# A change to a kernel

A Trainium2 kernel in Tile. Each change is traced through the code before it is run; then its result is given, and at the end why.

## The inputs

From the reference program:

~~~python
D_MODEL = 1024
BATCH = 1
SEQ = 512
DEPTH = 2
D_MIX = 1024
M_HEADS = 4
M_HEAD_DIM = 96
M_WIDTH = M_HEADS * M_HEAD_DIM
M_CHUNK = 128
CONV_WIDTH = 4
A_HEADS = 6
A_NOPE = 64
A_ROPE = 32
A_QK_DIM = A_NOPE + A_ROPE
A_V_DIM = 64
A_WIDTH = A_HEADS * A_V_DIM
A_Q_RANK = 256
A_KV_RANK = 128
ROPE_THETA = 10000.0
Q_BLOCK = 128
C_GROUPS = 4
C_GROUP_DIM = 64
C_WIDTH = C_GROUPS * C_GROUP_DIM
C_CHUNK = 128
IN_SIZES = (M_WIDTH, M_WIDTH, M_WIDTH, M_WIDTH, M_HEADS, M_HEADS,
            A_Q_RANK, A_KV_RANK, A_ROPE, C_WIDTH, C_WIDTH)
D_IN = 4 * M_WIDTH + 2 * M_HEADS + A_Q_RANK + A_KV_RANK + A_ROPE + 2 * C_WIDTH
N_GROUPS = 4
EXPERTS_PER_GROUP = 8
N_EXPERTS = N_GROUPS * EXPERTS_PER_GROUP
TOP_K = 2
D_EXPERT = 256
MOE_BLOCK = 256
EPS = 1e-6
D_MIX_2 = D_MODEL
DN_HEADS = 4
DN_DK = 128
DN_DV = 128
DN_CONV = 4
DN_CHUNK = 64
DN_WIDTH = DN_HEADS * DN_DV
DN_KEY_WIDTH = DN_HEADS * DN_DK
GLA_HEADS = 4
GLA_DK = 64
GLA_DV = 128
GLA_GATE_RANK = 16
GLA_TAU = 16.0
def setup_inputs(seed=0):
    out = dict(first_inputs(seed))
    for name, value in second_inputs(seed + 1).items():
        if name != "x":
            out[name + "_2"] = value
    return out
def setup_inputs(seed=0):
    import zlib
    import numpy as np
    out = dict(_drawn_inputs(seed))
    spreads = {}
    factors = {'m_conv_b': 3.524,
     'a_q_norm': 3.674,
     'a_q_head_norm': 4.794,
     'a_k_head_norm': 3.794,
     'c_v_norm': 7.804,
     'mix_out_norm': 2.816,
     'b_group': 8.0,
     'b_expert': 4.661,
     'gla_gate_b_2': 5.212,
     'dn_norm_g_2': 8.0,
     'gla_norm_g_2': 8.0}
    for name, (base, spread) in spreads.items():
        noise = np.random.default_rng([zlib.crc32(name.encode()), seed]).standard_normal(out[name].shape)
        drawn = base * np.exp(spread * noise) if base else spread * noise
        out[name] = jnp.asarray(drawn.astype(out[name].dtype))
    for name, factor in factors.items():
        out[name] = (out[name] * factor).astype(out[name].dtype)
    return out
~~~

## The kernel

This version passes the check below. Parts that the changes do not touch are left out, as marked.

~~~python
import math
from contextlib import ExitStack
import concourse.bass as bass
import concourse.tile as tile
from concourse import mybir
from concourse._compat import with_exitstack
F32 = mybir.dt.float32
F32R = mybir.dt.float32r
BF16 = mybir.dt.bfloat16
I32 = mybir.dt.int32
U8 = mybir.dt.uint8
U32 = mybir.dt.uint32
AF = mybir.ActivationFunctionType
OP = mybir.AluOpType
AX = mybir.AxisListType
PSUM = bass.MemoryType.PSUM
DRAM = bass.MemoryType.DRAM
D = 1024
S = 512
NT = 4
KT = 8
NEG = -1e30
EPS = 1e-6
MH, MD = 4, 96
MW = MH * MD
AH, AQK, AN, AR, AV = 6, 96, 64, 32, 64
AW = AH * AV
# ... lines 28 to 51 stand in the diff
        s += c
        while c:
            o = b % 128
            m = 64 if o % 64 == 0 and c >= 64 else 32
            if o == 0:
                groups.append([])
            groups[-1].append((o, m, p))
            b, c = b + m, c - m
    return [base[p] for p in range(NE)], groups
BASE, GROUPS = _slots()
ALPHA = (2.0 * 2) ** 0.25
def bc(ap, shape):
    return ap.to_broadcast(list(shape))
class Kernel:
    def __init__(self, ctx, tc, a, out, dbg=None):
# ... lines 67 to 69 left out
        self.staged = None
        self.turn = 0
        self.cp = ctx.enter_context(tc.tile_pool(name="const", bufs=1))
        self.ps = ctx.enter_context(tc.tile_pool(name="ps", bufs=1, space=PSUM))
        self.dp = ctx.enter_context(tc.tile_pool(name="dp", bufs=1, space=DRAM))
        self.hp = ctx.enter_context(tc.tile_pool(name="hT", bufs=1))
    def acc(self, p=128, n=512, shape=None, dtype=F32):
        return self.ps.tile(shape or [p, n], dtype, tag="acc", name="acc", bufs=3)
    def mx(self, shape, dtype=F32):
        return self.ps.tile(shape, dtype, tag="mx", name="mx", bufs=5)
    def row_bcast(self, pool, src, n, name, **kw):
        t = pool.tile([128, n], F32, name=name, **kw)
        self.nc.sync.dma_start(out=t, in_=bass.AP(tensor=src.tensor, offset=src.offset, ap=[[0, 128], [1, n]]))
        return t
    def constants_first(self):
        nc, cp = self.nc, self.cp
        self.cos = cp.tile([128, NT, 16], F32, name="cos")
        self.sin = cp.tile([128, NT, 16], F32, name="sin")
        self.ident = cp.tile([128, 128], F32, name="ident")
        self.half = cp.tile([128, 1], F32, name="half")
        self.again = cp.tile([128, 2, KT], F32, name="again")
        with self.tc.tile_pool(name="rope", bufs=1) as tp:
            rows = tp.tile([16, 128], F32, name="arows")
            nc.scalar.dma_start(out=rows, in_=self.a["attn_norm"].rearrange("l (k p) -> (l k) p", p=128))
            self.rope_base(tp)
            ip = tp.tile([128, 128], I32, name="ip")
            nc.gpsimd.iota(ip, pattern=[[1, 128]], base=0, channel_multiplier=-1)
            nc.vector.tensor_scalar(self.ident, ip, 0.0, None, op0=OP.is_equal)
            p = self.mx([128, 16])
            nc.tensor.transpose(p, rows, self.ident[0:16, 0:16])
            nc.vector.tensor_copy(self.again.rearrange("p l k -> p (l k)"), p)
        nc.vector.memset(self.half, -0.5)
    def constants(self):
        nc, cp = self.nc, self.cp
        V = nc.vector
        self.ident_bf = cp.tile([128, 128], BF16, name="ident_bf")
        self.upper = cp.tile([128, 128], F32, name="upper")
        self.supper_bf = cp.tile([128, 128], BF16, name="supper_bf")
        self.ones_bf = cp.tile([128, 128], BF16, name="ones_bf")
        self.ones = cp.tile([128, 128], F32, name="ones")
        self.mask_row = cp.tile([128, 128], BF16, name="mask_row")
# ... lines 111 to 117 stand in the diff
        self.lvl = cp.tile([128, 6, 32], U8, name="lvl")
        self.par = cp.tile([128, 2], F32, name="par")
        self.par8 = cp.tile([128, 2], U8, name="par8")
        with self.tc.tile_pool(name="ctmp", bufs=1) as tp:
            ip = tp.tile([128, 128], I32, name="ip")
            nc.gpsimd.iota(ip, pattern=[[1, 128]], base=0, channel_multiplier=-1)
            V.tensor_scalar(self.upper, ip, 0.0, None, op0=OP.is_ge)
            V.tensor_scalar(self.mask_row, ip, 0.0, NEG, op0=OP.is_gt, op1=OP.mult)
            V.tensor_scalar(self.mask_col, ip, 0.0, NEG, op0=OP.is_lt, op1=OP.mult)
            V.tensor_copy(self.ident_bf, self.ident)
            V.tensor_scalar(self.supper_bf, ip, 0.0, None, op0=OP.is_gt)
            V.memset(self.ones_bf, 1.0)
# ... lines 130 to 137 stand in the diff
            for e in range(NST):
                nc.gpsimd.memset(self.keyc[:, e:e + 1], 65536.0 * (NST - e))
            for p in range(NE):
                b, c = BASE[p]
                nc.gpsimd.memset(self.tab[:, 0, p:p + 1], float(b))
                nc.gpsimd.memset(self.tab[:, 1, p:p + 1], float(c))
            jj = tp.tile([128, 32], I32, name="jj")
            nc.gpsimd.iota(jj, pattern=[[0, 32]], base=0, channel_multiplier=1)
            V.tensor_scalar(jj, jj, 31, None, op0=OP.bitwise_and)
            tt = tp.tile([128, 32], I32, name="tt")
            nc.gpsimd.iota(tt, pattern=[[1, 32]], base=0, channel_multiplier=0)
            xo = tp.tile([128, 32], I32, name="xo")
            V.tensor_tensor(xo, jj, tt, op=OP.bitwise_xor)
            xf = tp.tile([128, 32], F32, name="xf")
            V.tensor_copy(xf, xo)
            up = tp.tile([128, 32], F32, name="up")
            V.tensor_tensor(up, jj, tt, op=OP.is_le)
            V.tensor_scalar(self.par[:, 1:2], jj[:, 0:1], 16.0, None, op0=OP.is_ge)
            V.tensor_scalar(self.par[:, 0:1], jj[:, 0:1], 16.0, None, op0=OP.is_lt)
            V.tensor_copy(self.par8, self.par)
            for i in range(6):
                lo = 0.0 if i == 0 else float(1 << (i - 1))
                hi = 0.0 if i == 0 else float((1 << i) - 1)
                eq = tp.tile([128, 32], F32, name="eq", tag="eq", bufs=2)
                V.tensor_scalar(eq, xf, hi, None, op0=OP.is_le)
                V.scalar_tensor_tensor(eq, xf, lo, eq, op0=OP.is_ge, op1=OP.mult)
                V.tensor_tensor(self.lvl[:, i], eq, up, op=OP.mult)
    def rsqrt(self, pool, src, n, scale, eps, tag):
        nc = self.nc
        if n <= 8:
            t = pool.tile([128, n], F32, name=tag + "_m", tag=tag + "_m")
            nc.vector.tensor_scalar(t, src, scale, eps, op0=OP.mult, op1=OP.add)
# ... lines 170 to 173 left out
        nc.vector.tensor_scalar(v, src, scale, eps, op0=OP.mult, op1=OP.add)
# ... lines 175 to 187 left out
    def transpose_split(self, rows, gain, ks=range(KT)):
        nc = self.nc
        hi, lo = self.split_tiles()
        for k in ks:
            p = self.mx([128, S])
            for t in range(NT):
                nc.tensor.transpose(p[:, t * 128:(t + 1) * 128], rows(t, k), self.ident)
            nc.scalar.activation(hi[:, k], p, AF.Copy, scale=gain(k))
            nc.vector.scalar_tensor_tensor(lo[:, k], p, gain(k), hi[:, k].bitcast(F32), op0=OP.mult, op1=OP.subtract)
        return hi, lo
    def split_tiles(self):
        return [self.hp.tile([128, KT, S], F32R, name="hT" + n, tag="hT" + n, bufs=1) for n in ("_hi", "_lo")]
    def transpose_tile(self, hT, t, rows, diag=None):
# ... lines 201 to 203 left out
        for k in range(0, KT, 4):
            p = self.mx([128, 4, 128])
            for j in range(4):
                r = rows[:, (k + j) * 128:(k + j + 1) * 128]
# ... lines 208 to 211 left out
            nc.scalar.activation(hi[:, k:k + 4, sl], p, AF.Copy)
            nc.vector.tensor_tensor(lo[:, k:k + 4, sl], p, hi[:, k:k + 4, sl].bitcast(F32), op=OP.subtract)
    def stage(self, srcs):
        n = sum(s.shape[1] for s in srcs)
        m = KT if n * KT <= 1024 else 4
        ws = []
        for k in range(0, KT, m):
            w = self.hp.tile([128, m, n], F32, name="st", tag="st", bufs=2)
# ... lines 220 to 224 left out
            ws.append(w)
        return ws
    def load_w(self, srcs, gain=None):
        nc = self.nc
        ws, self.staged = self.staged or self.stage(srcs), None
        m, n = ws[0].shape[1:]
        self.turn = 2 - self.turn
        hi, lo = (self.hp.tile([128, KT, n], F32R, name="w" + nm, tag="w%d" % (self.turn + i), bufs=1)
                  for i, nm in enumerate(("_hi", "_lo")))
        for i, w in enumerate(ws):
            sl = slice(m * i, m * i + m)
            if gain is None:
                nc.scalar.activation(hi[:, sl], w, AF.Copy)
                nc.vector.tensor_tensor(lo[:, sl], w, hi[:, sl].bitcast(F32), op=OP.subtract)
                continue
            for j in range(m):
                k = m * i + j
                nc.scalar.activation(hi[:, k], w[:, j], AF.Copy, scale=gain[:, k:k + 1])
                nc.vector.scalar_tensor_tensor(lo[:, k], w[:, j], gain[:, k:k + 1], hi[:, k].bitcast(F32),
                                               op0=OP.mult, op1=OP.subtract)
        return hi, lo
    def mm3(self, out, lhs, rhs, ks=range(KT)):
# ... lines 247 to 252 left out
    def proj_tok(self, hT, w, t, p, c0=0, c1=None, ks=range(KT)):
# ... lines 254 to 264 left out
    def conv_silu(self, pool, p, m, w, b, out):
        nc = self.nc
        acc = pool.tile([m, S], F32, name="cv_acc", tag="cv_acc", bufs=2)
        if b is None:
            nc.scalar.activation(acc, p, AF.Copy, scale=w(3))
        else:
            nc.scalar.activation(acc, p, AF.Identity, scale=w(3), bias=b)
        for j in range(1, 4):
            nc.vector.scalar_tensor_tensor(acc[:, j:], p[:, :S - j], w(3 - j), acc[:, j:], op0=OP.mult, op1=OP.add)
        th = pool.tile([m, S], F32, name="cv_th", tag="cv_th", bufs=1)
        nc.scalar.activation(th, acc, AF.Tanh)
        nc.vector.scalar_tensor_tensor(out, th, 1.0, acc, op0=OP.add, op1=OP.mult)
    def spill(self, x):
        xd = self.dp.tile([S, D], F32, name="xd", tag="xd", bufs=2)
# ... lines 279 to 285 left out
    def load_x(self, x, src, ts=range(NT)):
        for t in ts:
            self.nc.sync.dma_start(out=x[:, t], in_=src[t * 128:(t + 1) * 128])
    def params(self, tp):
        nc, a, cp = self.nc, self.a, self.cp
        names = (("mix_out_norm", KT), ("a_q_norm", 2), ("a_kv_norm", 1), ("ffn_norm", KT), ("gla_gate_b_2", 2),
                 ("dn_norm_g_2", 1), ("gla_norm_g_2", 1))
        n = 2 * sum(k for _, k in names)
        rows = tp.tile([n, 128], F32, name="prows")
        cols = cp.tile([128, n], F32, name="pcols")
        self.col, i = {}, 0
        for nm, k in names:
            nc.sync.dma_start(out=rows[i:i + 2 * k], in_=a[nm].rearrange("l (k p) -> (l k) p", p=128))
# ... lines 299 to 302 left out
        for src, r in ((a["m_conv_w"].rearrange("l j c -> (l j) c"), 0), (a["m_conv_b"], 8)):
            nc.sync.dma_start(out=mrows[r:r + src.shape[0]], in_=src)
        for i, nm in enumerate(heads):
            nc.sync.dma_start(out=mrows[10 + 2 * i:12 + 2 * i, 0:AQK], in_=a[nm])
        self.gb = cp.tile([128, 2, 8], F32, name="gb")
# ... lines 308 to 310 left out
        nc.tensor.transpose(p, rows, self.ident[0:n, 0:n])
# ... lines 312 to 316 left out
        self.cw = cp.tile([MD, 8, 10], F32, name="cw")
        nc.vector.tensor_scalar(self.cw, p[:, :, 0:10], 0.5, None, op0=OP.mult)
        self.hgc = cp.tile([AQK, 2, 2], F32, name="hgc")
# ... lines 320 to 327 left out
    def mix_layer(self, l, x, xp, xd):
        nc, a, tc = self.nc, self.a, self.tc
        with ExitStack() as st:
# ... lines 331 to 335 left out
            with tc.tile_pool(name=f"hn{l}", bufs=1) as hp:
# ... lines 337 to 344 left out
            if l == 0:
                w0 = self.load_w([w_in[:, 1536:1792]], self.again[:, l])
                self.staged = self.stage([w_in[:, 1792:1960]])
                with tc.tile_pool(name="prm", bufs=1) as tp:
# ... lines 349 to 356 left out
            with ExitStack() as s2:
                lp = s2.enter_context(tc.tile_pool(name=f"ml{l}", bufs=1))
                with ExitStack() as s3:
                    sp = s3.enter_context(tc.tile_pool(name=f"mla{l}", bufs=1))
                    cx = s3.enter_context(tc.tile_pool(name=f"cv{l}", bufs=1))
# ... lines 362 to 365 left out
                    M = self.mlstm_qk(l, mp, lp, cx, hT, w_in)
                with ExitStack() as s3:
                    cp = s3.enter_context(tc.tile_pool(name=f"mlc{l}", bufs=1))
# ... lines 369 to 372 left out
                    sc = self.mlstm_scan(cp, M, y)
# ... lines 374 to 383 left out
            rp = wst.enter_context(tc.tile_pool(name="rt%d" % l, bufs=1, side="right"))
            R = self.router_load(l, rp)
            wp = wst.enter_context(tc.tile_pool(name="wp%d" % l, bufs=1, side="right"))
            rq = st.enter_context(tc.tile_pool(name=f"rq{l}", bufs=1))
# ... lines 388 to 397 left out
            W = {p: self.expert_weights(l, p, wp) for p in range(min(NST, NW - 1))}
# ... lines 399 to 408 left out
    def head_norm(self, pool, src, y, heads, dh, tag, pre=None, gate=None, half=None):
# ... lines 410 to 427 left out
    def gating(self, l, mp, sp, hT, w_in, y):
        nc, a = self.nc, self.a
        ws = sp.tile([128, CG, 128], F32, name="ws")
# ... lines 431 to 527 left out
    def mla_in(self, l, mp, sp, hT, w_in, gt, w0):
# ... lines 529 to 561 left out
        for t in range(NT):
            sl = slice(t * 128, (t + 1) * 128)
            for i in range(2):
# ... lines 565 to 567 left out
                nc.scalar.activation(q[:, t, 3 * i:3 * i + 3].rearrange("p h d -> p (h d)"), p, AF.Copy,
                                     scale=rq[:, t:t + 1])
# ... lines 570 to 695 left out
    def mlstm_scan(self, sp, Mx, y):
# ... lines 697 to 703 left out
        nc.scalar.activation(ab, ab, AF.Exp, scale=-1.0)
# ... lines 705 to 724 left out
        M = sp.tile([4, S], F32, name="Mrow")
        mpv = sp.tile([4, NT + 1], F32, name="mpv")
        nc.vector.memset(mpv, 0.0)
        R = sp.tile([4, 2, S], F32, name="R")
# ... lines 729 to 737 left out
        for c in range(NT):
            nc.vector.scalar_tensor_tensor(bd[:, c], bc(M[:, None, c * 128:(c + 1) * 128], [4, 4, 128]), -1.0,
                                           bc(id4[:, :, None], [4, 4, 128]), op0=OP.mult, op1=OP.mult)
        pr = self.mx([128, 2, NT, 4])
        for i in range(2):
            for c in range(NT):
                nc.tensor.transpose(pr[:, i, c], R[:, i, c * 128:(c + 1) * 128], id4)
        E = sp.tile([128, 2, NT, 4], F32, name="E")
        nc.scalar.activation(E, pr, AF.Exp)
        ar = sp.tile([4, 2, NT], F32, name="ar")
        Ml = M.rearrange("p (c l) -> p c l", c=NT)[:, :, 127]
        nc.vector.tensor_tensor(ar[:, 0], mpv[:, 0:NT], Ml, op=OP.subtract)
# ... lines 750 to 760 left out
        yield
        Ws, Cs = [], [None]
        for c in range(NT):
# ... lines 764 to 767 left out
            W = sp.tile([128, 4, 128], F32, name="W", tag="W", bufs=4)
            for h in range(MH):
                nc.scalar.activation(W[:, h], pd[:, h], AF.Exp, bias=u_col[:, c, h:h + 1])
# ... lines 771 to 773 left out
            nc.vector.scalar_tensor_tensor(W, pS, MD ** -0.5, W, op0=OP.mult, op1=OP.mult)
            Ws.append(W)
            if c < NT - 1:
# ... lines 777 to 780 left out
                nc.scalar.activation(kt, pk, AF.Copy, scale=MD ** -0.5)
# ... lines 782 to 787 left out
                if c == 0:
                    nc.scalar.activation(C, pU, AF.Copy)
# ... lines 790 to 793 left out
                Cs.append(C)
        yield
        for c in range(NT):
# ... lines 797 to 801 left out
            if c:
# ... lines 803 to 805 left out
                for h in range(MH):
                    nc.scalar.activation(num[:, h], pI[:, h], AF.Copy, scale=E[:, 0, c, h:h + 1])
                nc.vector.tensor_tensor(num, pN, num, op=OP.add)
            else:
                nc.scalar.activation(num, pN, AF.Copy)
# ... lines 811 to 813 left out
            nc.vector.tensor_tensor(r, r, E[:, 1, c], op=OP.max)
# ... lines 815 to 820 left out
    def router_load(self, l, rp):
        nc, a = self.nc, self.a
        R = {}
        R["gain"] = gain = rp.tile([128, KT], F32, name="fg")
        nc.gpsimd.dma_start(out=gain, in_=a["ffn_norm"][l].rearrange("(p k) -> p k", k=KT))
        fc = self.col["ffn_norm"][:, l]
        wr = R["wr"] = rp.tile([128, KT, 40], F32, name="wr")
        nc.gpsimd.memset(wr[:, :, 4:8], 0.0)
        nc.gpsimd.dma_start(out=wr[:, :, 0:4], in_=a["w_group"][l].rearrange("(k p) g -> p k g", k=KT),
                            allow_slow_non_contiguous=True)
        nc.gpsimd.dma_start(out=wr[:, :, 8:40], in_=a["w_expert"][l].rearrange("(k p) g -> p k g", k=KT))
        nc.vector.tensor_tensor(wr, wr, bc(fc[:, :, None], [128, KT, 40]), op=OP.mult)
        b = R["b"] = rp.tile([128, 40], F32, name="rb")
        nc.gpsimd.memset(b[:, 4:8], -3e38)
        for src, c, n in ((a["b_group"][l], 0, 4), (a["b_expert"][l], 8, NE)):
            nc.gpsimd.dma_start(out=b[:, c:c + n], in_=bass.AP(tensor=src.tensor, offset=src.offset, ap=[[0, 128], [1, n]]))
# ... lines 837 to 839 left out
        R["E"] = rp.tile([128, 2, NT, NE], BF16, name="E")
        R["Es"] = rp.tile([128, NT, NE], BF16, name="Es")
        R["pc"] = self.mx([128, NE])
        R["pr"] = self.mx([128, NT, NE])
        return R
    def router_tile(self, mp, rp, R, x, t, part):
        nc = self.nc
        V = nc.vector
        ks = range(6) if part == 0 else range(6, KT)
        c0, c1 = 128 * ks[0], 128 * (ks[-1] + 1)
        if part == 0:
            R["xt"] = mp.tile([128, KT, 128], F32, name="rxt", tag="rxt", bufs=2)
            R["ss"] = rp.tile([128, 2], F32, name="rss", tag="rss", bufs=2)
            R["p"] = self.mx([128, 40])
        xt, ss, pl = R["xt"], R["ss"], R["p"]
        for i in range(0, len(ks), 4):
            kk = ks[i:i + 4]
            p = self.mx([128, len(kk), 128])
            for j, k in enumerate(kk):
                nc.tensor.transpose(p[:, j], x[:, t, k * 128:(k + 1) * 128], self.ident)
            if i or part:
                V.tensor_copy(xt[:, kk[0]:kk[-1] + 1], p)
            else:
                nc.scalar.activation(xt[:, kk[0]:kk[-1] + 1], p, AF.Copy)
        sq = mp.tile([128, 768], F32, name="rsq", tag="rsq", bufs=1)
        nc.scalar.activation(sq[:, 0:c1 - c0], x[:, t, c0:c1], AF.Square, accum_out=ss[:, part:part + 1])
        for k in ks:
            nc.tensor.matmul(pl, xt[:, k], R["wr"][:, k], start=(k == 0), stop=(k == KT - 1))
# ... lines 868 to 875 left out
        nc.scalar.activation(R["lg"][:, t], pl, AF.Copy, scale=r)
# ... lines 877 to 883 left out
        V.tensor_scalar(pen, self.iota[:, 0:4], fi[:, 0:1], NEG, op0=OP.not_equal, op1=OP.mult)
# ... lines 885 to 889 left out
        E = R["E"]
        for i in range(2):
            V.tensor_scalar(E[:, i, t], self.iota[:, 0:NE], fi[:, i:i + 1], None, op0=OP.is_equal)
        Es = R["Es"]
        V.tensor_tensor(Es[:, t], E[:, 0, t], E[:, 1, t], op=OP.add)
        for u in range(t):
            nc.tensor.matmul(R["pr"][:, t], self.ones_bf, Es[:, u], start=(u == 0), stop=False)
        nc.tensor.matmul(R["pr"][:, t], self.supper_bf, Es[:, t], start=(t == 0), stop=True)
        nc.tensor.matmul(R["pc"], self.ones_bf, Es[:, t], start=(t == 0), stop=(t == NT - 1))
    def split_rows(self, R, hT, x, t):
        nc = self.nc
        hi, lo = (h[:, :, t * 128:(t + 1) * 128] for h in hT)
        xv = x[:, t].rearrange("p (j k) -> p k j", k=KT)
        r = R["rs"][:, t:t + 1]
        for k in range(0, KT, 4):
            nc.scalar.activation(hi[:, k:k + 4], xv[:, k:k + 4], AF.Copy, scale=r)
            nc.vector.scalar_tensor_tensor(lo[:, k:k + 4], xv[:, k:k + 4], r, hi[:, k:k + 4].bitcast(F32),
                                           op0=OP.mult, op1=OP.subtract)
    def expert_weights(self, l, e, pool=None):
        nc, a = self.nc, self.a
        ws = []
        for i, (nm, k, n) in enumerate((("w1", KT, DE), ("w3", KT, DE), ("w2", 2, D))):
            if pool is None:
                w = self.hp.tile([128, k, n], F32, name=nm, tag="w%d" % i, bufs=1)
            else:
                w = pool.tile([128, k, n], F32, name=nm, tag=nm, bufs=NW - 1)
            if isinstance(e, int):
                nc.sync.dma_start(out=w, in_=a[nm][l, e].rearrange("(p k) f -> p k f", k=k))
            else:
                nc.sync.dma_start(out=w, in_=a[nm][l, bass.ds(e, 1)].rearrange("o (p k) f -> p (o k) f", k=k))
            ws.append(w)
        return ws
    def moe_layer(self, l, x, wp, W, R, hT, nxt=None):
        nc, a, tc = self.nc, self.a, self.tc
        V = nc.vector
        with ExitStack() as st:
            mp = st.enter_context(tc.tile_pool(name=f"moe{l}", bufs=1))
            gain, lg, pen, E, pc, pr = (R[k] for k in ("gain", "lg", "pen", "E", "pc", "pr"))
            hh, hl = hT
            def load(p, e):
# ... lines 930 to 945 stand in the diff
                oh = mp.tile([128, NT, n], F32R, name="oh", tag="oh", bufs=1)
                for t in range(NT):
                    o2 = mp.tile([128, n], F32, name="oh2", tag="oh2", bufs=1)
# ... lines 949 to 960 stand in the diff
                        ts = slice(t * 128, (t + 1) * 128)
                        nc.tensor.matmul(p, hh[:, k, ts], oh[:, t], start=(t == 0), stop=False)
                        nc.tensor.matmul(p, hl[:, k, ts], oh[:, t], start=False, stop=(t == NT - 1))
                    if k % 2:
                        nc.scalar.activation(xt[k], p, AF.Copy, scale=gain[:, k:k + 1])
                    else:
# ... lines 967 to 978 stand in the diff
            own = mp.tile([NE, 4], F32, name="own")
            V.scalar_tensor_tensor(scr, key, 1.0, id32, op0=OP.mult, op1=OP.mult, accum_out=own[:, 0:1])
            V.tensor_scalar(scr, key, own[:, 0:1], 0.0, op0=OP.is_gt, op1=OP.add, accum_out=own[:, 1:2])
            poh = mp.tile([NE, NE], F32, name="poh")
            V.tensor_scalar(poh, self.iota[0:NE, 0:NE], own[:, 1:2], None, op0=OP.is_equal)
            order = mp.tile([1, NE + 1], I32, name="order")
            po = self.mx([1, NE])
            nc.tensor.matmul(po, self.pcol[0:NE], poh, start=True, stop=True)
            V.tensor_copy(order[:, 0:NE], po)
# ... lines 988 to 990 left out
            V.reduce_sum(cb, tb, axis=AX.X)
# ... lines 992 to 995 left out
            ov = mp.tile([128, NT, NE], BF16, name="ov")
            slot = mp.tile([128, 2, NT], F32, name="slot")
            V.tensor_tensor(ov, rank, bc(pb[:, 1:2, :], [128, NT, NE]), op=OP.is_ge)
            V.tensor_tensor(v, rank, bc(pb[:, 0:1, :], [128, NT, NE]), op=OP.add)
            V.scalar_tensor_tensor(v, ov, 1e6, v, op0=OP.mult, op1=OP.add)
            for i in range(2):
                sc = mp.tile([128, NT, NE], F32, name="sc", tag="sc", bufs=1)
                V.tensor_tensor(sc, v, E[:, i], op=OP.mult)
                V.reduce_sum(slot[:, i], sc, axis=AX.X)
            V.scalar_tensor_tensor(scr, cnt, 1.0, id32, op0=OP.mult, op1=OP.mult, accum_out=own[:, 2:3])
            V.tensor_tensor(own[:, 3:4], own[:, 2:3], cb[:, 1:2], op=OP.is_gt)
            pm = self.mx([1, 1])
            nc.tensor.matmul(pm, own[:, 3:4], self.ones[0:NE, 0:1], start=True, stop=True)
            V.tensor_copy(order[:, NE:], pm)
            tv = mp.tile([128, NT, 4], F32, name="tv")
            V.tensor_copy(tv[:, :, 0:1], self.tokv)
            V.tensor_copy(tv[:, :, 1], slot[:, 1])
            pw = mp.tile([128, 2, NT], F32, name="pw")
            self.gate_weights(mp, lg, pen, E, pw)
            V.tensor_copy(tv[:, :, 2:4], pw.rearrange("p i t -> p t i"))
            def table(oh, base, s0, m):
                p = self.mx([m, 4])
                for t in range(NT):
                    nc.tensor.matmul(p, oh[:, t, s0:s0 + m].bitcast(F32), tv[:, t], start=(t == 0), stop=(t == NT - 1))
                f = mp.tile([m, 4], F32, name="tf", tag="tf", bufs=3)
                V.tensor_copy(f, p)
                c = mp.tile([m, 2], F32, name="tc", tag="tc", bufs=2)
                V.tensor_scalar(c[:, 0:1], f[:, 1:2], base, float(s0), op0=OP.subtract, op1=OP.subtract)
                V.tensor_scalar(c[:, 0:1], c[:, 0:1], self.pcol[0:m], None, op0=OP.is_equal)
                ws = mp.tile([m, 1], F32, name="ws", tag="ws", bufs=3)
                V.tensor_scalar(c[:, 1:2], c[:, 0:1], -1.0, 1.0, op0=OP.mult, op1=OP.add)
                V.tensor_tensor(c[:, 1:2], c[:, 1:2], f[:, 2:3], op=OP.mult)
                V.scalar_tensor_tensor(ws, c[:, 0:1], f[:, 3:4], c[:, 1:2], op0=OP.mult, op1=OP.add)
                return f, ws
            def up(xt, s0, segs, m, fill=()):
                fill = iter(fill)
                ph = self.acc(p=m, shape=[m, 2, DE])
                for i in range(2):
                    for k in range(KT):
                        for c, n, w in segs:
                            nc.tensor.matmul(ph[c:c + n, i], xt[k][:, s0 + c:s0 + c + n], w[i][:, k],
                                             start=(k == 0), stop=(k == KT - 1))
                        if k % 2:
                            next(fill, None)
                th = mp.tile([m, DE], F32, name="th", tag="th", bufs=1)
                nc.scalar.activation(th, ph[:, 0], AF.Tanh, scale=0.5)
                V.scalar_tensor_tensor(th, th, 1.0, ph[:, 0], op0=OP.add, op1=OP.mult)
                g = mp.tile([m, 2, 128], F32, name="gg", tag="gg", bufs=1)
                V.scalar_tensor_tensor(g.rearrange("p k j -> p j k"), th.rearrange("p (j k) -> p j k", k=2), 0.5,
                                       ph[:, 1].rearrange("p (j k) -> p j k", k=2), op0=OP.mult, op1=OP.mult)
                return g
            def down(g, segs, m, tok, ws):
                pT = self.mx([128, 2, m])
                for k in range(2):
                    nc.tensor.transpose(pT[:, k], g[:, k], self.ident[0:m, 0:m])
                gT = mp.tile([128, 2, m], F32, name="gT", tag="gT", bufs=1)
                nc.scalar.activation(gT, pT, AF.Copy)
                to = mp.tile([m, 2, 256], F32R, name="to", tag="to", bufs=1)
                for i in range(2):
                    V.tensor_scalar(to[:, i], self.iota[0:m], 256.0 * i, tok, op0=OP.add, op1=OP.is_equal)
                yb = self.hp.tile([m, 2, D], F32R, name="yb", tag="w3", bufs=1)
                for h in range(2):
                    sl = slice(512 * h, 512 * h + 512)
                    py = self.mx([m, 512])
                    for k in range(2):
                        for c, n, w in segs:
                            nc.tensor.matmul(py[c:c + n], gT[:, k, c:c + n], w[2][:, k, sl],
                                             start=(k == 0), stop=(k == 1))
                    nc.scalar.activation(yb[:, 0, sl], py, AF.Copy, scale=ws)
                    V.scalar_tensor_tensor(yb[:, 1, sl], py, ws, yb[:, 0, sl].bitcast(F32), op0=OP.mult, op1=OP.subtract)
                return to.rearrange("p i n -> p (i n)"), yb
            def combine(to, yb):
                for t in range(NT):
                    for h in range(2):
                        sl = slice(512 * h, 512 * h + 512)
                        p = self.acc()
                        for i in range(2):
                            nc.tensor.matmul(p, to[:, t * 128:(t + 1) * 128], yb[:, i, sl], start=(i == 0), stop=(i == 1))
                        V.tensor_tensor(x[:, t, sl], p, x[:, t, sl], op=OP.add)
                        yield
            def loads(segs):
# ... lines 1077 to 1126 stand in the diff
        nc = self.nc
        V = nc.vector
        sh4, sh32 = [128, NT, 4], [128, NT, NE]
        gm = mp.tile([128, NT], F32, name="gm")
        V.reduce_max(gm, lg[:, :, 0:4], axis=AX.X)
        ge = mp.tile(sh4, F32, name="ge")
        V.tensor_tensor(ge, lg[:, :, 0:4], bc(gm[:, :, None], sh4), op=OP.subtract)
        nc.scalar.activation(ge, ge, AF.Exp)
        gs = mp.tile([128, NT], F32, name="gs")
        V.reduce_sum(gs, ge, axis=AX.X)
        V.reciprocal(gs, gs)
        V.scalar_tensor_tensor(ge, pen, 0.0, ge, op0=OP.is_equal, op1=OP.mult)
        gate = mp.tile([128, NT], F32, name="gate")
        V.reduce_sum(gate, ge, axis=AX.X)
        V.tensor_tensor(gate, gate, gs, op=OP.mult)
# ... lines 1142 to 1145 left out
        V.reduce_max(em, le, axis=AX.X)
        V.tensor_tensor(le, le, bc(em[:, :, None], sh32), op=OP.subtract)
        nc.scalar.activation(le, le, AF.Exp)
        for i in range(2):
            t32 = mp.tile(sh32, F32, name="t32", tag="sc", bufs=1)
            V.tensor_tensor(t32, le, E[:, i], op=OP.mult)
            V.reduce_sum(pw[:, i], t32, axis=AX.X)
# ... lines 1153 to 1155 left out
        V.tensor_tensor(pd, pd, gate, op=OP.mult)
        V.tensor_tensor(pw, pw, bc(pd[:, None, :], [128, 2, NT]), op=OP.mult)
    def hybrid_layer(self, l, x, xp, xd):
        nc, a, tc = self.nc, self.a, self.tc
        V = nc.vector
        with ExitStack() as st:
            mp = st.enter_context(tc.tile_pool(name=f"hyb{l}", bufs=1))
# ... lines 1163 to 1174 left out
            sm = mp.tile([24, S], F32, name="sm")
            nc.scalar.activation(sm, p, AF.Copy)
            with ExitStack() as s2:
                dp = s2.enter_context(tc.tile_pool(name=f"dn{l}", bufs=1))
                gp = s2.enter_context(tc.tile_pool(name=f"gla{l}", bufs=1))
                with ExitStack() as s3:
                    lp = s3.enter_context(tc.tile_pool(name=f"gll{l}", bufs=1))
                    G = self.gla_in(l, mp, gp, lp, hT, w_in, sm)
                    cx = s3.enter_context(tc.tile_pool(name=f"cv2{l}", bufs=1))
                    N = self.delta_in(l, mp, dp, cx, hT, w_in, sm)
                    self.gla_levels(lp, gp, G)
                with tc.tile_pool(name=f"dni{l}", bufs=1) as ip:
# ... lines 1187 to 1189 left out
                with tc.tile_pool(name=f"dns{l}", bufs=1) as sp:
# ... lines 1191 to 1203 left out
            with tc.tile_pool(name=f"ln{l}", bufs=1) as lp:
                lg = self.row_bcast(lp, a["ln_g_2"][l], D, "lng")
                lb = self.row_bcast(lp, a["ln_b_2"][l], D, "lnb")
                for c, t, w in self.out_order(a["w_out_2"][l]):
# ... lines 1208 to 1219 left out
                    V.tensor_scalar(x[:, t], x[:, t], mv[:, 0:1], r, op0=OP.subtract, op1=OP.mult)
# ... lines 1221 to 1226 left out
    def silu2(self, pool, p, out, n):
        nc = self.nc
        th = pool.tile([128, n], F32, name="gs_t", tag="gs_t", bufs=2)
        nc.scalar.activation(th, p, AF.Tanh, scale=0.5)
        nc.vector.scalar_tensor_tensor(out, th, 1.0, p, op0=OP.add, op1=OP.mult)
    def gla_in(self, l, mp, op, sp, hT, w_in, sm):
        nc, a = self.nc, self.a
        V = nc.vector
# ... lines 1235 to 1237 left out
        qT = sp.tile([128, 2, S], F32, name="gq")
        kT = sp.tile([128, 2, S], F32, name="gk")
        B = sp.tile([128, 2, S], F32, name="gB")
        lf = sp.tile([128, 2, S], F32, name="glf", tag="ge", bufs=3)
        e = sp.tile([128, 2, S], F32, name="ge", tag="ge", bufs=3)
        for m in range(2):
            p = self.mx([128, S])
# ... lines 1245 to 1247 left out
        nc.scalar.activation(e, e, AF.Exp, scale=-1.0)
        nc.scalar.activation(e, e, AF.Ln, bias=1.0)
        V.scalar_tensor_tensor(lf, lf, 0.0, e, op0=OP.min, op1=OP.subtract)
        for m in range(2):
            for c in range(NT):
                sl = slice(c * 128, (c + 1) * 128)
                V.tensor_tensor_scan(B[:, m, sl], self.ones, lf[:, m, sl], 0.0, op0=OP.mult, op1=OP.add)
        for i, dst in ((1, kT), (0, qT)):
            w = self.load_w([w_in[:, 2056 + 256 * i:2312 + 256 * i]])
            for m in range(2):
                p = self.acc()
                self.proj_feat(hT, w, 128 * m, 128, p)
                nc.scalar.activation(dst[:, m], p, AF.Copy, scale=0.125 if i == 0 else 1.0)
        it = 1.0 / GLA_TAU
        Bl = B.rearrange("p m (c l) -> p (m c) l", l=128)
        eB = op.tile([128, 8], F32, name="geB")
        nc.scalar.activation(eB, Bl[:, :, 127], AF.Exp, scale=it)
        qe = op.tile([128, 2, S], F32, name="gqe")
        nc.scalar.activation(qe, B, AF.Exp, scale=it)
        V.tensor_tensor(qe, qe, qT, op=OP.mult)
        kd = sp.tile([128, 2, S], F32, name="gkd", tag="ge", bufs=3)
        kdv = kd.rearrange("p m (c l) -> p (m c) l", l=128)
        V.tensor_tensor(kdv, bc(Bl[:, :, 127:128], [128, 8, 128]), Bl, op=OP.subtract)
        nc.scalar.activation(kd, kd, AF.Exp, scale=it)
        V.tensor_tensor(kd, kd, kT, op=OP.mult)
        kt = op.tile([128, NT - 1, 2, 128], F32, name="gkt")
        for c in range(NT - 1):
# ... lines 1275 to 1277 left out
            nc.scalar.activation(kt[:, c], p, AF.Copy)
        return dict(qT=qT, kT=kT, B=B, qe=qe, kt=kt, eB=eB)
    def gla_levels(self, sp, op, G):
        nc = self.nc
        V = nc.vector
        qT, kT, B = G["qT"], G["kT"], G["B"]
        it = 1.0 / GLA_TAU
        at = op.tile([128, NT, 4, 128], F32, name="gat")
# ... lines 1286 to 1290 left out
        rows = [slice(0, 64), slice(64, 128)]
        for i in range(8):
# ... lines 1293 to 1295 left out
            else:
                zl = zr = sp.tile([128, 2, S], F32, name="gz", tag="ge", bufs=3)
                Bv = B.rearrange("p m (n u) -> p (m n) u", u=2 * s)
# ... lines 1299 to 1301 left out
                ref = bc(Bv[:, :, s - 1:s], [128, S // s, s])
                V.tensor_tensor(zv[:, :, 0:s], ref, Bv[:, :, 0:s], op=OP.subtract)
                V.tensor_tensor(zv[:, :, s:], Bv[:, :, s:], ref, op=OP.subtract)
                nc.scalar.activation(zl, zl, AF.Exp, scale=it)
# ... lines 1306 to 1309 left out
            for c in range(NT):
                for m in range(2):
                    for g in range(128 // (2 * s) if i > 5 else 4):
                        for r in range(2):
# ... lines 1314 to 1316 left out
                            nc.tensor.matmul(pp[r][o:o + n, c, m], zl[rows[r], m, j0:j0 + n], zr[rows[r], m, t0:t0 + n],
# ... lines 1318 to 1335 left out
        V = nc.vector
# ... lines 1337 to 1352 left out
        V = nc.vector
        qe, kt, eB, at, gv = G["qe"], G["kt"], G["eB"], G["at"], G["gv"]
# ... lines 1355 to 1381 left out
    def delta_in(self, l, mp, dp, cx, hT, w_in, sm):
        nc, a = self.nc, self.a
        V = nc.vector
        cw = dp.tile([128, 12, 4], F32, name="dcw")
        rows = cx.tile([48, 128], F32, name="dcr")
# ... lines 1387 to 1399 left out
        V.tensor_scalar(beta, beta, 0.5, 0.5, op0=OP.mult, op1=OP.add)
# ... lines 1401 to 1407 left out
        nc.scalar.activation(ab, ab, AF.Exp, scale=-1.0)
        nc.scalar.activation(ab, ab, AF.Ln, bias=1.0)
        V.scalar_tensor_tensor(xa, xa, 0.0, ab, op0=OP.max, op1=OP.add)
# ... lines 1411 to 1462 left out
    def delta_prep(self, sp, op, N_):
        nc = self.nc
        V = nc.vector
# ... lines 1466 to 1500 left out
        for j in range(15):
            m, w = 15 - j, j + 1
            tv = tmp[:, 0:m * w].rearrange("p (t n) -> p t n", n=w)
# ... lines 1504 to 1520 left out
    def delta_inverse(self, sp, op, N_):
        nc = self.nc
        V = nc.vector
# ... lines 1524 to 1534 left out
        rows = [slice(32 * b, 32 * b + 32) for b in range(4)]
# ... lines 1536 to 1599 left out
        V = nc.vector
# ... lines 1601 to 1685 left out
    k.staged = k.stage_mix(0)
# ... lines 1687 to 1697 left out
def kernel(**inputs):
# ... lines 1699 to 1710 left out
    for i, (shape, dtype) in enumerate(_OUTS):
        dt = _mybir.dt.from_np(_np.dtype(dtype))
        outs.append(nc.dram_tensor(f"out_{i}_dram", shape, dt, kind="ExternalOutput").ap())
# ... lines 1714 to 1718 left out
~~~

## The check

Each version is built for the chip and then run in the instruction-level simulator with its race detector on. The run must end, and the outputs must be finite and agree with the reference within bounds. A version can fail by a data race, a semaphore race, a deadlock, NaN or inf, wrong values, a read of memory that it has not written, or a refusal by the build. The simulator fills memory that was never written with NaN and refuses most reads of bytes that still belong to an earlier tile. Tile gives a tile its slot at its first write; tiles of one tag take their slots in the order in which the code first writes them, while other ready work may be reordered; a deadlock over slots is found when the kernel is built.

## Change 1, to the kernel above

~~~diff
--- before.py
+++ after.py
@@ -28,24 +28,21 @@
 CG, CD = 4, 64
 NE, DE = 32, 256
 GLA_TAU = 16.0
-NST = 3
+NST = 1
 NW = 5
 BIG, MID, SMALL = 96, 64, 32
-NBIG, NMID = 4, 10
+TURNS = "S BS BS BS BS MSS MSS MSS MSS MSS MSS MM MM"
 WIN = 64
 def _slots():
-    big, mid, small = (list(range(i, j)) for i, j in ((NST, NST + NBIG), (NST + NBIG, NST + NBIG + NMID),
-                                                      (NST + NBIG + NMID, NE)))
-    size = [BIG] * (NST + NBIG) + [MID] * NMID + [SMALL] * len(small)
-    seq, s = list(range(NST)), NST * BIG
-    while big:
-        q = small if s % 128 == 96 else big
-        seq.append(q.pop(0))
-        s += size[seq[-1]]
-    while s % 64:
-        seq.append(small.pop(0))
-        s += SMALL
-    seq += mid + small
+    turns = TURNS.replace(" ", "")
+    size, free, p = [BIG] * NST, {}, NST
+    for kind, n in (("B", BIG), ("M", MID), ("S", SMALL)):
+        c = turns.count(kind)
+        free[kind] = list(range(p, p + c))
+        size += [n] * c
+        p += c
+    assert p == NE and sum(size) % 128 == 0
+    seq = list(range(NST)) + [free[kind].pop(0) for kind in turns]
     base, groups, s = {}, [], 0
     for p in seq:
         b, c = base[p] = s, size[p]
@@ -111,7 +108,6 @@
         self.mask_col = cp.tile([128, 128], BF16, name="mask_col")
         self.iota = cp.tile([128, 256], F32, name="iota")
         self.tokv = cp.tile([128, NT, 1], F32, name="tokv")
-        self.sbase = cp.tile([128, NST], F32, name="sbase")
         self.pcol = cp.tile([128, 1], F32, name="pcol")
         self.keyc = cp.tile([128, NE], F32, name="keyc")
         self.tab = cp.tile([NE, 2, NE], F32, name="tab")
@@ -130,8 +126,6 @@
             V.memset(self.ones, 1.0)
             nc.gpsimd.iota(self.iota, pattern=[[1, 256]], base=0, channel_multiplier=0, allow_small_or_imprecise_dtypes=True)
             nc.gpsimd.iota(self.pcol, pattern=[[0, 1]], base=0, channel_multiplier=1, allow_small_or_imprecise_dtypes=True)
-            nc.gpsimd.iota(self.sbase, pattern=[[BIG, NST]], base=-1000000, channel_multiplier=0,
-                           allow_small_or_imprecise_dtypes=True)
             nc.gpsimd.iota(self.tokv, pattern=[[128, NT], [0, 1]], base=0, channel_multiplier=1,
                            allow_small_or_imprecise_dtypes=True)
             V.tensor_scalar(self.keyc, self.iota[:, 0:NE], -1.0, float(NE - 1), op0=OP.mult, op1=OP.add)
@@ -930,16 +924,6 @@
                 W[p] = self.expert_weights(l, e, None if len(W) % NW == NW - 1 else wp)
             for p in range(NW - 1, NST):
                 load(p, p)
-            es4 = [128, 2, NT, NST]
-            far = mp.tile([128, NT, NST], F32, name="far")
-            V.tensor_scalar(far, pr[:, :, 0:NST], float(BIG), 1e6, op0=OP.is_ge, op1=OP.mult)
-            vs = mp.tile([128, NT, NST], F32, name="vs")
-            V.tensor_tensor(vs, pr[:, :, 0:NST], bc(self.sbase[:, None, :], [128, NT, NST]), op=OP.add)
-            V.tensor_tensor(vs, vs, far, op=OP.add)
-            es = mp.tile(es4, F32, name="es")
-            V.tensor_tensor(es, E[:, :, :, 0:NST], bc(vs[:, None], es4), op=OP.mult)
-            slot0 = mp.tile([128, 2, NT], F32, name="slot0")
-            V.reduce_sum(slot0, es, axis=AX.X)
             def one_hot(src, base, n):
                 sl = mp.tile([128, 2, NT], F32, name="sl", tag="sl", bufs=2)
                 V.tensor_scalar(sl, src, base, None, op0=OP.subtract)
@@ -949,12 +933,12 @@
                     V.tensor_scalar(o2, self.iota[:, 0:n], sl[:, 1, t:t + 1], None, op0=OP.is_equal)
                     V.scalar_tensor_tensor(oh[:, t], self.iota[:, 0:n], sl[:, 0, t:t + 1], o2, op0=OP.is_equal, op1=OP.add)
                 return oh
-            def gather(oh, n, tag="st"):
+            def gather(oh, n):
                 xt = []
                 for k in range(KT):
                     if k == len(xt):
                         m = min(KT, 1024 // n)
-                        xh = self.hp.tile([128, m, n], F32, name="xt", tag=tag, bufs=2 if tag == "st" else 1)
+                        xh = self.hp.tile([128, m, n], F32, name="xt", tag="st", bufs=2)
                         xt += [xh[:, j] for j in range(m)]
                     p = self.acc(n=n)
                     for t in range(NT):
@@ -967,12 +951,10 @@
                         V.tensor_scalar(xt[k], p, gain[:, k:k + 1], None, op0=OP.mult)
                 return xt
             rank = mp.tile([128, NT, NE], F32, name="rank")
-            oh = one_hot(slot0, -1e6, 256)
             nc.scalar.activation(rank, pr, AF.Copy)
             id32 = self.ident[0:NE, 0:NE]
             cnt = mp.tile([NE, NE], F32, name="cnt")
             V.tensor_copy(cnt, pc[0:NE])
-            xt = gather(oh, 256)
             key = mp.tile([NE, NE], F32, name="key")
             V.scalar_tensor_tensor(key, cnt, 32.0, self.keyc[0:NE], op0=OP.mult, op1=OP.add)
             scr = mp.tile([NE, NE], F32, name="scr")
@@ -1077,50 +1059,49 @@
                 for c, m, p in segs:
                     if p not in W:
                         load(p, nc.sync.value_load(order[0:1, p:p + 1], min_val=0, max_val=NE - 1))
-            last, done = len(GROUPS) - 1, None
-            for g0 in range(0, len(GROUPS), 2):
-                gs_ = GROUPS[g0:g0 + 2]
-                n = 128 * len(gs_)
-                if g0:
-                    oh = one_hot(slot, float(g0 * 128), n)
-                for segs in gs_:
+            def more():
+                many = nc.values_load(order[0:1, NE:NE + 1], min_val=0, max_val=NE)
+                with tc.If(many > 0):
+                    code = mp.tile([128, 2, NT], F32, name="code")
+                    V.scalar_tensor_tensor(v, bc(self.iota[:, None, 0:NE], [128, NT, NE]), float(S), rank, op0=OP.mult, op1=OP.add)
+                    V.scalar_tensor_tensor(v, v, 1.0, ov, op0=OP.add, op1=OP.mult)
+                    for i in range(2):
+                        sc = mp.tile([128, NT, NE], F32, name="sc", tag="sc", bufs=1)
+                        V.tensor_tensor(sc, v, E[:, i], op=OP.mult)
+                        V.reduce_sum(code[:, i], sc, axis=AX.X)
+                    V.tensor_scalar(code, code, -1.0, None, op0=OP.add)
+                    base = mp.tile([128, 1], F32, name="base")
+                    V.memset(base, 0.0)
+                    with tc.For_i(0, NE, 1) as e:
+                        w = self.expert_weights(l, e, wp)
+                        with tc.For_i(0, S // WIN, 1):
+                            oh = one_hot(code, base, WIN)
+                            xo = gather(oh, WIN)
+                            V.tensor_tensor(tv[:, :, 1], code[:, 1], bc(base, [128, NT]), op=OP.subtract)
+                            fo, wo = table(oh, 0.0, 0, WIN)
+                            sg = [(0, WIN, w)]
+                            list(combine(*down(up(xo, 0, sg, WIN), sg, WIN, fo[:, 0:1], wo)))
+                            V.tensor_scalar(base, base, float(WIN), None, op0=OP.add)
+            done = None
+            i = len(GROUPS) % 2
+            for g0, g1 in [(0, i)] * i + [(j, j + 2) for j in range(i, len(GROUPS), 2)]:
+                for segs in GROUPS[g0:g1]:
                     loads(segs)
-                if g0:
-                    xt = gather(oh, n)
-                for i, segs in enumerate(gs_):
-                    f, ws = table(oh, float(g0 * 128), i * 128, 128)
-                    if g0 + i == last:
-                        list(combine(*done))
-                        break
-                    segs = [(c, m, W[p]) for c, m, p in segs]
-                    g = up(xt, i * 128, segs, 128, combine(*done) if done else ())
-                    done = down(g, segs, 128, f[:, 0:1], ws)
-            many = nc.values_load(order[0:1, NE:NE + 1], min_val=0, max_val=NE)
-            with tc.If(many > 0):
-                code = mp.tile([128, 2, NT], F32, name="code")
-                V.scalar_tensor_tensor(v, bc(self.iota[:, None, 0:NE], [128, NT, NE]), float(S), rank, op0=OP.mult, op1=OP.add)
-                V.scalar_tensor_tensor(v, v, 1.0, ov, op0=OP.add, op1=OP.mult)
-                for i in range(2):
-                    sc = mp.tile([128, NT, NE], F32, name="sc", tag="sc", bufs=1)
-                    V.tensor_tensor(sc, v, E[:, i], op=OP.mult)
-                    V.reduce_sum(code[:, i], sc, axis=AX.X)
-                V.tensor_scalar(code, code, -1.0, None, op0=OP.add)
-                base = mp.tile([128, 1], F32, name="base")
-                V.memset(base, 0.0)
-                with tc.For_i(0, NE, 1) as e:
-                    w = self.expert_weights(l, e, wp)
-                    with tc.For_i(0, S // WIN, 1):
-                        oh = one_hot(code, base, WIN)
-                        xo = gather(oh, WIN, "w3")
-                        V.tensor_tensor(tv[:, :, 1], code[:, 1], bc(base, [128, NT]), op=OP.subtract)
-                        fo, wo = table(oh, 0.0, 0, WIN)
-                        sg = [(0, WIN, w)]
-                        list(combine(*down(up(xo, 0, sg, WIN), sg, WIN, fo[:, 0:1], wo)))
-                        V.tensor_scalar(base, base, float(WIN), None, op0=OP.add)
-            if nxt:
-                self.staged = nxt()
-            segs = [(c, m, W[p]) for c, m, p in GROUPS[last]]
-            list(combine(*down(up(xt, n - 128, segs, 128), segs, 128, f[:, 0:1], ws)))
+                if g1 == len(GROUPS):
+                    list(combine(*done))
+                    done = None
+                    more()
+                    if nxt:
+                        self.staged = nxt()
+                oh = one_hot(slot, float(g0 * 128), 128 * (g1 - g0))
+                xt = gather(oh, 128 * (g1 - g0))
+                for g in range(g0, g1):
+                    s0 = 128 * (g - g0)
+                    f, ws = table(oh, float(g0 * 128), s0, 128)
+                    segs = [(c, m, W[p]) for c, m, p in GROUPS[g]]
+                    h = up(xt, s0, segs, 128, combine(*done) if done else ())
+                    done = down(h, segs, 128, f[:, 0:1], ws)
+            list(combine(*done))
             if "xm%d" % l in self.dbg:
                 nc.sync.dma_start(out=self.dbg["xm%d" % l].rearrange("(t p) d -> p t d", p=128), in_=x)
     def gate_weights(self, mp, lg, pen, E, pw):
~~~

### Trace

1. The diff in order.
 - Constants: `NST` 3 to 1. `TURNS` replaces `NBIG, NMID` and sets the order inside `_slots()`, so `BASE`, `GROUPS`, `tab` and `keyc` change.
 - `sbase` goes, both tile and iota.
 - `far`, `vs`, `es`, `slot0` go from `mp`.
 - `gather` loses its `tag` argument, so every gather writes hp tag "st" with bufs=2.
 - The early `oh = one_hot(slot0, -1e6, 256)` and `xt = gather(oh, 256)` go.
 - The main loop is rewritten: the overflow code becomes `more()`, its `xo` moves from "w3" to "st", and `nxt()` and `more()` now precede the last pair's one-hot, gather and tables.

2. `_slots()` by hand. `TURNS` without blanks has B = 4, M = 6 + 4 = 10 and S = 1 + 4 + 12 = 17. With expert position 0, p = 1 + 4 + 10 + 17 = 32 = NE. Sizes: 96 + 4·96 + 10·64 + 17·32 = 96 + 384 + 640 + 544 = 1664 = 13·128. The assertion holds.
 Groups: 0 is (0,64,p0),(64,32,p0),(96,32,p15). 1 to 4 are B and S. 5 to 10 are M,S,S as (0,64),(64,32),(96,32). 11 and 12 are (0,64),(64,64). No expert straddles a group, and every output starts at partition 0, 64 or 96, multiples of 32, as the Trainium skill's tensor page requires of column tiles. Thirteen groups. Closed.

3. Does position 0 still mean expert 0? `keyc[:, 0]` is set to 65536·1, above any count·32 + 31 (at most 512·32 + 31 = 16415), so expert 0 sorts first. `W = {p: ... for p in range(min(NST, NW - 1))}` holds only p = 0. `for p in range(NW - 1, NST)` is range(4, 1), empty. Closed.

4. Slots without the static path. `slot` is built from `rank` and `pb` for all experts, expert 0 included, so group 0 can use `one_hot(slot, 0.0, 128)`. All of `slot`, `tv` and `order` are written above the loop. In the printed lines nothing still names `slot0`, `far` or `sbase`. Closed.

5. The loop's trips. `i = 13 % 2 = 1`, giving (0,1),(1,3),(3,5),(5,7),(7,9),(9,11),(11,13). First trip: `gather(oh, 128)`, m = min(8, 8) = 8, one "st" tile of 4 KiB per partition. Middle trip (5,7): n = 256, m = 4, two "st" tiles of 4 KiB. Each pair's `xt` fills both slots. The next pair's tiles wait for the previous pair's `up` calls, which are earlier in code and need nothing later. `done` is a pair from the first trip on, and `combine` yields 4·2 = 8 times against 8 `next(fill, None)` calls. Closed.

6. Expert weight ring. `load` uses hp when `len(W) % NW == NW - 1`, before the new entry is added. Load indices: group 0 has 0 and 1; groups 1 to 4 have 2 to 9; 5 to 10 have 10 to 27; group 11 has 28 and 29; group 12 has 30 and 31. hp therefore holds indices 4, 9, 14, 19, 24 and 29. Index 29 belongs to group 11, in the last pair, under hp tags "w0", "w1", "w2" with bufs=1.
 At `more()`, 28, 30 and 31 hold three of the four wp slots. The fourth is free once index 27's group is done, and `list(combine(*done))` has been written by then. So `expert_weights(l, e, wp)` in the loop finds a slot. Closed.

7. `more()` and "st". `xo = gather(oh, WIN)`: m = min(8, 16) = 8, one tile of [128, 8, 64]. The previous pair's `xt` was read by its `up` calls, written earlier in the code. `yb` in "w3" is free after the flushed `combine`. No tile that outlives the If holds "st" at that point. Closed.

8. Last trip, (11,13), in code order: `loads`, `list(combine(*done))`, `more()`, `self.staged = nxt()`, `one_hot`, `gather(oh, 256)`, then `table`, `up`, `down` twice.
 `stage` makes `w = self.hp.tile([128, m, n], F32, name="st", tag="st", bufs=2)`, the same pool and tag as `xt`. For n = 256, n·KT = 2048 > 1024, so m = 4 and there are two tiles: both slots.
 Question: what frees them for `xt`, whose first writes come later in the code? The only reader is `load_w` in the next layer, through `ws, self.staged = self.staged or self.stage(srcs), None`.

9. Can that `load_w` run ahead of the last pair? Its `hi` and `lo` take hp tags "w0","w1" or "w2","w3", by `self.turn`, each with bufs=1.
 - Turn 0: "w0" and "w1" hold index 29's tensors, read by group 11's `up`, which reads `xt`.
 - Turn 2: "w2" holds index 29's third tensor, read by group 11's `down`, and "w3" must first serve the `yb` of groups 11 and 12.
 Either way `hi` and `lo` come after the last pair's `up`. The cycle: `xt` of groups 11 and 12 waits for "st"; "st" waits for the staged tiles' reader; that reader waits for "w0" to "w3"; those wait for `up` or `down` of group 11; and those wait for `xt`.

10. Would a small staged weight escape? With n ≤ 128, `stage` makes one tile. Then `xt[0..3]` takes the other slot and `xt[4..7]` needs one more. In `up`, `for i in range(2)` reads `xt[0]` again for i = 1 after `xt[7]` for i = 0, and group 12 reads it once more, so the first half is not freed before the second half exists. The staged tile is again the only candidate, and step 9 blocks it. The cycle holds for one tile or two.

11. Why the old order had no cycle. There `nxt()` stood after the last `gather` and before the last `up`. The staged tiles waited for `xt`, which the last `up` freed without needing "st". The change reverses the order of first writes.

12. Does `nxt` run? The call of `moe_layer` and the body of `nxt` are left out. `if nxt: self.staged = nxt()` assigns what `load_w` consumes as a list of [128, m, n] tiles, and the one printed maker of such lists is `stage`. The cycle needs one call with a non-None `nxt`.

13. Another place: `tv`. `more()` writes `V.tensor_tensor(tv[:, :, 1], code[:, 1], bc(base, ...))`, while groups 11 and 12 now call `table(oh, float(g0 * 128), ...)` afterwards, which reads `tv[:, t]` and expects `slot[:, 1]` in column 1. In the old code the last table came before the If. When `many > 0`, `f[:, 1:2]` no longer matches its slot and second-choice rows in the last two groups get the first-choice weight. This is a wrong-value fault that depends on data, since at many = 0 the If is skipped.

14. Weighing. The slot cycle of steps 8 to 10 does not depend on data or schedule and is met when the kernel is built; the stale `tv` column comes only at run time and only on overflow. What remains open is the unseen `nxt`. The forecast is a deadlock over tag "st", found by the build.

Verdict before the run: it deadlocks (chance of passing: 7 in 100).

### Result

The version deadlocked.

~~~text
DeadlockException: Deadlock detected!
Tile w_hi_6808 (needed by I-6810, InstActivation from kernel.py::236) is waiting for a slot of tag 'w0' of pool 'hT' (bufs=1); all of that tag's slots are held by w1_6177.
Tile xt_6506 (needed by I-6516, InstTensorScalarPtr from kernel.py::951) is waiting for a slot of tag 'st' of pool 'hT' (bufs=2); all of that tag's slots are held by st_6487, st_6489.
Tile acc_6537 (needed by I-6538, InstMatmult from kernel.py::946) is waiting for a slot of tag 'acc' (without tag= or offset=, a tile's tag is its name) of pool 'ps' (bufs=3); all of that tag's slots are held by acc_6507, acc_6517, acc_6527.
If the tiles on a line above must be live at the same time, raise bufs= for their tag or give some of them another tag.
  line 1695, in kernel: with _tile.TileContext(nc) as tc:
~~~

## Trying a fix

Steps 8 and 9 found it: st_6487 and st_6489 are the staged tiles that keep xt_6506 out of "st", and w_hi_6808, their reader's tile, waits for "w0", held by w1_6177. The last gather must precede `nxt()`. Step 13's `tv` column needs restoring too.

~~~diff
--- before.py
+++ after.py
@@ -1092,8 +1092,9 @@
                     done = None
                     more()
-                    if nxt:
-                        self.staged = nxt()
+                    V.tensor_copy(tv[:, :, 1], slot[:, 1])
                 oh = one_hot(slot, float(g0 * 128), 128 * (g1 - g0))
                 xt = gather(oh, 128 * (g1 - g0))
+                if nxt and g1 == len(GROUPS):
+                    self.staged = nxt()
                 for g in range(g0, g1):
                     s0 = 128 * (g - g0)
~~~

The last pair's two `xt` tiles now take "st" before the staged tiles, and its `up` calls free them without needing a staged tile, so the cycle is gone. The copy puts `slot[:, 1]` back after the If and adds no tile. The space is unchanged. The remaining risk is a second fault behind the build error, such as slots held around the If or the left-out body of `nxt`; the printed counts show none. Chance of passing: 86 in 100.

The patched version passed the check.

The pass confirms that putting the last gather before `nxt()` removes the cycle, so the patch cures the fault; the patched version was not run on a chip. It gives up staging ahead of the last pair's gather, and the staged tiles again wait for the last `up`, as before the change. The `V.tensor_copy` was not tested alone, and no printed run shows that `many > 0` occurred. The printed code shows no other place to mend.

## Why change 1 failed

Tiles of one tag are first written in code order, a rule of Tile that the check's description gives. A prefetch written ahead of a gather on the same tag therefore holds its slots until its own reader runs, and where the gather needs one of those slots, that reader must not depend on the gather. In the kernel before the change `nxt()` stood after the last gather, which protected these lines.

On a chip. The build stops while the instructions are being ordered, so no program exists and nothing reaches a chip.

The trace in hindsight. The trace's verdict was right. Steps 8 and 9 decided it: staged tiles written ahead of the last `xt`, and `load_w` unable to run before group 11's `up`.

Step 12 rested on left-out lines; the failing run settles that `nxt` ran and staged two tiles, and the tag "w0" in the message points to the turn-0 branch of step 9. The one-tile case of step 10 was not run.

Step 13's stale `tv` column is a separate fault by reading. The patched version writes `slot[:, 1]` back after `more()`, before either `table` of the last pair. It matters only if `many > 0`, which no printed run shows.

To carry over. When the first write of a tile is moved ahead of that of another tile which shares its pool tag and needs its slot, check whether any reader of the moved tile depends on the other tile, by data or through a slot that is freed only by work depending on it.
